# A change to a kernel

A Trainium2 kernel in Tile for eight cores. Each change is traced through the code before it is run; then its result is given, and at the end why.

## The inputs

From the reference program:

~~~python
D_MODEL = 1024
BATCH = 1
SEQ = 512
DEPTH = 1
PLE_DIM = 256
D_FF = 2816
GM_HEADS = 4
GM_HEAD_DIM = 128
GM_WIDTH = GM_HEADS * GM_HEAD_DIM
GM_CHUNK = 128
DN_HEADS = 4
DN_HEAD_DIM = 128
DN_WIDTH = DN_HEADS * DN_HEAD_DIM
DN_CHUNK = 64
N_DIR = 2
CONV_WIDTH = 5
MIX_WIDTH = GM_WIDTH + DN_WIDTH
EPS = 1e-6
SPLITS = (GM_WIDTH, 2 * GM_WIDTH, 2 * GM_WIDTH + 3 * DN_WIDTH, 2 * GM_WIDTH + 4 * DN_WIDTH,
          2 * GM_WIDTH + 4 * DN_WIDTH + N_DIR * DN_HEADS)
IN_COLS = 2 * GM_WIDTH + 4 * DN_WIDTH + 2 * N_DIR * DN_HEADS
kernel_name = 'hybrid_gmlp_gdn_macaron_encoder'
_drawn_inputs = setup_float32
def setup_float32(seed: int = 0) -> dict:
    key = jax.random.key(0)
    ks = jax.random.split(key, 32)
    f32 = jnp.float32
    L = DEPTH
    def nrm(i, shape, scale):
        return jax.random.normal(ks[i], shape, f32) * scale
    def gain(i, shape):
        return 1.0 + nrm(i, shape, 0.05)
    x = nrm(0, (BATCH, SEQ, D_MODEL), 1.0)
    p = nrm(1, (DEPTH, BATCH, SEQ, PLE_DIM), 1.0)
    a_log = jnp.log(jax.random.uniform(ks[13], (L, N_DIR, DN_HEADS), f32, 1.0, 16.0))
    dt = jnp.exp(jax.random.uniform(ks[14], (L, N_DIR, DN_HEADS), f32, math.log(1e-3), math.log(1e-1)))
    dt_bias = dt + jnp.log(-jnp.expm1(-dt))
    return {
        'x': x,
        'p': p,
        'ffn1_norm': gain(2, (L, D_MODEL)),
        'ffn1_w_gate': nrm(3, (L, D_MODEL, D_FF), D_MODEL ** -0.5),
        'ffn1_w_up': nrm(4, (L, D_MODEL, D_FF), D_MODEL ** -0.5),
        'ffn1_w_down': nrm(5, (L, D_FF, D_MODEL), D_FF ** -0.5),
        'mix_norm': gain(6, (L, D_MODEL)),
        'w_in': nrm(7, (L, D_MODEL, IN_COLS), D_MODEL ** -0.5),
        'gm_ln_g': gain(8, (L, GM_HEADS, GM_HEAD_DIM)),
        'gm_ln_b': nrm(9, (L, GM_HEADS, GM_HEAD_DIM), 0.02),
        'gm_ws': nrm(10, (L, GM_HEADS, GM_CHUNK, GM_CHUNK), GM_CHUNK ** -0.5),
        'gm_bs': 1.0 + nrm(11, (L, GM_HEADS, GM_CHUNK), 0.1),
        'dn_conv_w': nrm(12, (L, CONV_WIDTH, 3 * DN_WIDTH), CONV_WIDTH ** -0.5),
        'dn_a_log': a_log,
        'dn_dt_bias': dt_bias,
        'dn_out_norm': gain(15, (L, DN_HEAD_DIM)),
        'w_out': nrm(16, (L, MIX_WIDTH, D_MODEL), MIX_WIDTH ** -0.5),
        'ffn2_norm': gain(17, (L, D_MODEL)),
        'ffn2_w_gate': nrm(18, (L, D_MODEL, D_FF), D_MODEL ** -0.5),
        'ffn2_w_up': nrm(19, (L, D_MODEL, D_FF), D_MODEL ** -0.5),
        'ffn2_w_down': nrm(20, (L, D_FF, D_MODEL), D_FF ** -0.5),
        'ple_proj': nrm(21, (L, PLE_DIM, D_MODEL), PLE_DIM ** -0.5),
        'ple_norm': gain(22, (L, D_MODEL)),
        'ple_gate_norm': gain(23, (L, D_MODEL)),
        'ple_gate_w': nrm(24, (L, D_MODEL, D_MODEL), D_MODEL ** -0.5),
        'ple_gate_b': nrm(25, (L, D_MODEL), 0.02),
        'final_norm': gain(26, (D_MODEL,)),
    }
def setup_float32(seed=0):
    import zlib
    import numpy as np
    out = dict(_drawn_inputs(seed))
    spreads = {}
    factors = {'gm_ln_g': 3.47,
     'gm_ln_b': 8.0,
     'dn_out_norm': 3.674,
     'ffn2_norm': 3.811,
     'ple_norm': 10.168,
     'ple_gate_norm': 25.493,
     'ple_gate_b': 60.864}
    for name, (base, spread) in spreads.items():
        noise = np.random.default_rng([zlib.crc32(name.encode()), seed]).standard_normal(out[name].shape)
        drawn = base * np.exp(spread * noise) if base else spread * noise
        out[name] = __import__('jax').numpy.asarray(drawn.astype(out[name].dtype))
    for name, factor in factors.items():
        out[name] = (out[name] * factor).astype(out[name].dtype)
    return out
def setup_inputs():
    return {k: jnp.asarray(v).astype(jnp.bfloat16) for k, v in setup_float32(0).items()}
~~~

## The kernel

This version passes the check below. Parts that the changes do not touch are left out, as marked.

~~~python
import ml_dtypes
import numpy as np
import concourse.bass as bass
from concourse import mybir
AF = mybir.ActivationFunctionType
OP = mybir.AluOpType
BF = mybir.dt.bfloat16
F32 = mybir.dt.float32
I32 = mybir.dt.int32
GROUPS = [list(range(8))]
EPS = 1e-6
RB_MAGIC = 1597463007.0
def input_shard_spec():
    head = ("core_a", "core_b")
# ... lines 15 to 34 left out
        before = (i[:, None] <= i[None, :]) if d == 0 else (i[:, None] >= i[None, :])
        strict = before & (i[:, None] != i[None, :])
        slots = [np.where(before, 0.0, -1e30), np.where(strict, 0.0, -1e30)]
        for hf in range(2):
            slots.append(before[hf * 64 + p64, :].astype(np.float64))
        for hf in range(2):
# ... lines 41 to 53 left out
        bts.append(np.concatenate(slots, axis=1))
# ... lines 55 to 62 left out
def kernel(tc, ins, outs):
    nc = tc.nc
    pid = nc.partition_id()
    head = pid // 2
# ... lines 67 to 72 left out
    tabc = nc.inline_tensor(cf_np, name="tabc")
    def after(dep, on):
        tc.add_manual_dep(
            dep.ins, on.ins.name,
            mybir.DependencyInfo(mybir.DependencyClass.Sync, mybir.DependencyReason.DATA),
            reason="order",
        )
    with tc.sbuf_pool(name="sb", bufs=1) as pool, tc.psum_pool(name="ps", bufs=8) as pp:
        cur = [pool]
        def T(name, shape, dt=BF, tag=None, bufs=None, pl=None):
            kw = {}
            if tag:
                kw = dict(tag=tag, bufs=bufs or 1)
            return (pl or cur[-1]).tile(shape, dt, name=name, **kw)
        def open_pool(name):
            cm = tc.tile_pool(name=name, bufs=1, reuse_waits="tile")
            cur.append(cm.__enter__())
            return cm
        def close_pool(cm):
            cur.pop()
            cm.__exit__(None, None, None)
        def PS(name, dt=F32):
            return pp.tile([128, 512 if dt == F32 else 1024], dt, name=name, tag="bank")
        V, S, G, PE, SY = nc.vector, nc.scalar, nc.gpsimd, nc.tensor, nc.sync
        every0 = [T(f"every0_{i}", [128, 8, 4, 64]) for i in range(2)]
        every1 = [T(f"every1_{i}", [128, 8, 4, 64]) for i in range(2)]
        every2 = every0
        gall = T("gall", [128, 8, 1, 16])
        PIECES = ((0, 4), (4, 2), (6, 2))
        rs1 = [T(f"rs1_{i}", [128, 8, n, 64]) for i, (_, n) in enumerate(PIECES)]
        rs2 = rs1
        yrecv = T("yrecv", [128, 8, 2, 64])
        shared = [*[t[:] for t in every0], *[t[:] for t in every1], gall[:], yrecv[:], *[t[:] for t in rs1]]
        with tc.collective(replica_groups=GROUPS, shared_outs=shared, sems=16) as cc, \
# ... lines 107 to 116 left out
            xown = T("xown", [64, 1024])
            SY.dma_start(out=xown[:], in_=ins["x"][0])
            identt = T("identt", [128, 128])
# ... lines 120 to 127 stand in the diff
            def load_ffn(g_, u_, d_, which):
                r = []
                if g_ is not None:
                    r.append(SY.dma_start(out=g_[:], in_=ins[f"ffn{which}_w_gate"][0].rearrange("(k p) c -> p k c", p=128)))
                r.append(SY.dma_start(out=u_[:], in_=ins[f"ffn{which}_w_up"][0].rearrange("(k p) c -> p k c", p=128)))
                wd = ins[f"ffn{which}_w_down"][0]
                r.append(SY.dma_start(out=d_[:, 0:2, :], in_=wd[0:256, :].rearrange("(k p) c -> p k c", p=128)))
                r.append(SY.dma_start(out=d_[0:96, 2, :], in_=wd[256:352, :]))
                return r
            ones = T("ones", [128, 128])
            V.memset(ones[:], 1.0)
# ... lines 139 to 141 left out
            V.memset(epst[:], EPS)
            nhalf = T("nhalf", [128, 4], F32)
            V.memset(nhalf[:], -0.5)
            halfid = T("halfid", [128, 128])
            V.tensor_scalar(halfid[:], ident, 0.5, None, OP.mult)
            LNEXP, EXPTANH, SILU, GELU = "natural_log_exp_and_others", "exp_and_others", "silu_and_others", "gelu_apprx_tanh_and_others"
            table = S.preload_act_table_set
            def newton(v, n, name, iters=2):
                y0 = T(name + "_y0", [128, n], I32)
                V.tensor_scalar(y0[:], v.bitcast(I32), -0.5, RB_MAGIC, OP.mult, OP.add)
# ... lines 152 to 155 left out
                for it in range(iters):
                    t = T(f"{name}_t{it}", [128, n], F32)
                    yn = T(f"{name}_y{it + 1}", [128, n], F32)
                    if n == 1:
                        V.tensor_scalar(t[:], y, y, hv[:], OP.mult, OP.mult)
                        V.tensor_scalar(yn[:], t[:], 1.5, y, OP.add, OP.mult)
# ... lines 162 to 167 left out
            def rsqrt_act(src, n, scale, name):
                l = T(name + "_l", [128, n], F32)
                S.activation(l[:], src, AF.Ln, bias=epst[:], scale=scale)
                y = T(name + "_y", [128, n], F32)
                S.activation(y[:], l[:], AF.Exp, scale=-0.5)
                return y[:]
            def norm_T(parts, gcol, tag, out, before=None, wait=None, dest=None):
# ... lines 175 to 177 left out
                def sums(d0, n):
                    for k in range(d0, d0 + n):
                        PE.matmul(pn[:, 0:64], ones[:], sq[:, k, :], start=k == 0, stop=k == 7)
                for i, (hp, d0, n) in enumerate(parts):
# ... lines 182 to 187 left out
                    S.activation(sq[:, d0:d0 + n, :].rearrange("p k t -> p (k t)"), hp, AF.Square)
# ... lines 189 to 194 left out
                G.tensor_tensor(out[:, 6:8, :], hg[:, 6:8, :], y.unsqueeze(1).to_broadcast([128, 2, 64]), OP.mult)
# ... lines 196 to 199 left out
                if dest:
                    gather(dest[1][:], out[:, 4:8, :])
                return r
# ... lines 203 to 209 stand in the diff
                    cs = slice(d0 * 64, (d0 + n) * 64)
                    S.activation(hi[:, cs], hp, AF.Copy)
# ... lines 212 to 224 stand in the diff
            for dm in load_ffn(None, w1u, w1d, 1):
                after(dm, n0op)
            cols_r = T("cols_r", [40, 128])
            SY.dma_start(out=cols_r[0:8, :], in_=ins["mix_norm"][0].rearrange("(k p) -> k p", p=128))
            SY.dma_start(out=cols_r[8:16, :], in_=ins["ffn2_norm"][0].rearrange("(k p) -> k p", p=128))
            SY.dma_start(out=cols_r[16:24, :], in_=ins["ple_gate_norm"][0].rearrange("(k p) -> k p", p=128))
            SY.dma_start(out=cols_r[24:25, :], in_=ins["dn_out_norm"][0:1, :])
            for i in range(3):
                SY.dma_start(out=cols_r[25 + 5 * i:30 + 5 * i, :], in_=ins["dn_conv_w"][0, :, bass.ds(head * 128 + 512 * i, 128)])
            sc = T("sc", [128, 16])
            SY.dma_start(out=sc[:, 0:8], in_=ins["dn_a_log"][:, :, :].rearrange("o a b -> o (a b)").partition_broadcast(128).rearrange("p o d -> p (o d)"))
            SY.dma_start(out=sc[:, 8:16], in_=ins["dn_dt_bias"][:, :, :].rearrange("o a b -> o (a b)").partition_broadcast(128).rearrange("p o d -> p (o d)"))
            wi = ins["w_in"][0].rearrange("(k p) c -> p k c", p=128)
            wab16 = T("wab16", [128, 8, 16])
            SY.dma_start(out=wab16[:], in_=wi[:, :, 3072:3088])
            wz = T("wz", [128, 5, 8, 128])
            for j, off in enumerate((1536, 1024, 2048)):
                SY.dma_start(out=wz[:, j, :, :], in_=wi[:, :, bass.ds(head * 128 + off, 128)])
            tb = T("tb", [128, NB])
# ... lines 244 to 267 stand in the diff
            scf = T("scf", [128, 16], F32)
            ea = T("ea", [128, 8], F32)
# ... lines 270 to 272 left out
            idq = T("idq", [128, 4, 128])
            idc = T("idc", [128, 4, 64])
            def setup1():
                pc = PS("pc", BF)
                PE.transpose(pc[:, 0:40], cols_r[:], ident[0:40, 0:40])
                V.tensor_copy(colv[:], pc[:, 0:40])
                G.tensor_copy(idq[:], ident.unsqueeze(1).to_broadcast([128, 4, 128]))
                for hf in range(2):
                    hs = slice(hf * 64, (hf + 1) * 64)
                    G.tensor_copy(idc[hs, :, :], ident[hs, hs].unsqueeze(1).to_broadcast([64, 4, 64]))
                for j in range(15):
                    V.tensor_scalar(diag[:, j, :], ident, colv[:, 25 + j:26 + j], None, OP.mult)
                V.tensor_copy(scf[:], sc[:])
                for j in range(3):
                    G.memset(zp[j][:, 0:2], 0.0)
                    G.memset(zp[j][:, 514:516], 0.0)
                G.memset(ysend[:, :, 1, :], 0.0)
# ... lines 290 to 315 stand in the diff
                    if dk not in pds:
# ... lines 317 to 335 stand in the diff
                for r in range(8):
                    PE.matmul(pr[:, o:o + n * 64], halfid[:], recv[piece][:, r, :, :].rearrange("p a b -> p (a b)"),
                              start=False, stop=r == 7, skip_group_check=True)
            def reduce_norm(recv, prs, gcol, tag, out, wrhs, nw2, dest):
                parts = [(prs[0][:, 0:256], 0, 4), (prs[1][:, 0:256], 4, 4)]
                norm_T(parts, gcol, tag, out, lambda i: reduce_piece(recv, prs, i),
# ... lines 342 to 348 stand in the diff
            wout, plew, gw = T("wout", [128, 8, 1024]), T("plew", [128, 2, 1024]), T("gw", [128, 8, 1024])
# ... lines 350 to 355 stand in the diff
                          start=dk % 4 == 0, stop=False, skip_group_check=True)
            S.activation(ea[:], scf[:, 0:8], AF.Exp)
            n1 = T("n1", [128, 8, 64])
            h1p = reduce_norm(rs1, pr1, mixg, "m", n1, None, 0, every1)
            pw = PS("pw", BF)
            PE.transpose(pw[:, 0:128], ws_r[:], ident)
            pab = PS("pab")
            for hf in range(2):
                for k in range(8):
                    PE.matmul(pab[hf * 64:(hf + 1) * 64, 0:16], n1[:, k, :], wab16[:, k, :], start=k == 0, stop=k == 7)
            ab = T("ab", [128, 16], F32)
            V.tensor_tensor(ab[:, 0:8], pab[:, 0:8], scf[:, 8:16], OP.add)
# ... lines 368 to 375 left out
            V.scalar_tensor_tensor(sp[:], ab[:], 0.0, lab[:], OP.max, OP.add)
# ... lines 377 to 381 left out
            V.tensor_tensor(ghl[64:128, 0, :], gv16[64:128, :], ghl[64:128, 0, :], OP.subtract)
            gather(gall[:], ghl[:])
# ... lines 384 to 399 stand in the diff
                if j not in pz:
                    pz[j] = [PS(f"pz{j}a"), PS(f"pz{j}b")]
                for k in ks:
                    for hf in range(2):
                        PE.matmul(pz[j][hf][:, 0:256], wz[:, j, k, :], every1[k // 4][:, 4 * hf:4 * hf + 4, k % 4, :], start=k == 0, stop=k == 7)
            def zevac(j):
                r = V.tensor_copy(zp[j][:, 2:258], pz[j][0][:, 0:256])
                S.activation(zp[j][:, 258:514], pz[j][1][:, 0:256], AF.Copy)
                return r
            rows, pcv = [None] * 3, [None] * 3
            def conv(j, cs):
# ... lines 411 to 417 left out
            def silu2(j):
                rows[j] = T(f"rows{j}", [128, 4, 128])
                tw = T("tw", [128, 512], F32, tag="tw", bufs=2)
                S.activation(tw[:], pcv[j][:], AF.Tanh, scale=0.5)
                V.scalar_tensor_tensor(rows[j][:].rearrange("p c d -> p (c d)"), tw[:], 1.0, pcv[j][:], OP.add, OP.mult)
            def l2(r, nm):
                ss = l2_acts(r, nm)
                return l2_rest(r, nm, ss)
            def l2_acts(r, nm):
                jk = T("l2j" + nm, [128, 128], F32)
                ss = T("l2r" + nm, [128, 4], F32)
                for c in (2, 3):
                    S.activation(jk[:], r[:, c, :], AF.Square, accum_out=ss[:, c:c + 1])
                return ss
            def l2_rest(r, nm, ss):
                sq = T("l2s" + nm, [128, 2, 128], F32)
                V.tensor_tensor(sq[:], r[:, 0:2, :], r[:, 0:2, :], OP.mult)
                V.tensor_reduce(ss[:, 0:2], sq[:], mybir.AxisListType.X, OP.add)
                v = T("l2v" + nm, [128, 4], F32)
                V.tensor_scalar(ss[:], ss[:], 4 * EPS, None, OP.add)
                G.tensor_tensor(v[:], ss[:], nhalf[:], OP.pow)
                return v[:]
            def b4(col4):
                return col4.unsqueeze(2).to_broadcast([128, 4, 128])
            def scale4(out, in_, col4):
                for c in range(4):
                    V.tensor_scalar(out[:, c, :], in_[:, c, :], col4[:, c:c + 1], None, OP.mult)
# ... lines 445 to 458 left out
            for hf in range(2):
                gh = gs[:, 0, :].rearrange("p (c h) -> p h c", h=2)[:, hf, :]
                bh = gs[:, 1, :].rearrange("p (c h) -> p h c", h=2)[:, hf, :]
                for slot, (lhs, rhs) in enumerate(((Mh[hf], gh), (ones[:], gh), (Eh[hf], bh))):
                    PE.matmul(pgc[:, slot * 4:slot * 4 + 4], lhs, rhs, start=hf == 0 and slot == 0, stop=hf == 1, skip_group_check=True)
# ... lines 464 to 469 left out
            V.tensor_tensor(E5[:, 3, :], E5[:, 0, :], E5[:, 2, :], OP.add)
# ... lines 471 to 475 left out
            def decay(withb, slot, nm):
                pe = PS(nm)
                mask = tb[:, slot * 128:(slot + 1) * 128].unsqueeze(1).to_broadcast([128, 4, 128])
                PE.matmul(pe[:].rearrange("p (c m) -> p c m", c=4), ident, mask, start=True, stop=False, skip_group_check=True)
                for c in range(4):
                    o = pe[:, c * 128:(c + 1) * 128]
                    for hf in range(2):
                        PE.matmul(o, gb[:, 2 * c + hf, :], Mh[hf], start=False, stop=hf == 1 and not withb, skip_group_check=True)
                    if withb:
                        for hf in range(2):
                            PE.matmul(o, gb[:, 8 + 2 * c + hf, :], Eh[hf], start=False, stop=hf == 1, skip_group_check=True)
# ... lines 487 to 490 left out
            conv(0, range(4))
            pe2 = decay(True, 1, "e2")
            silu2(0)
            krow = rows[0]
            rk = l2(krow, "k")
# ... lines 496 to 501 stand in the diff
            nkb, kdc = T("nkb", [128, 4], F32), T("kdc", [128, 4], F32)
            V.scalar_tensor_tensor(nkb[:], rk, -1.0, beG, OP.mult, OP.mult)
            V.tensor_tensor(kdc[:], rk, ekd, OP.mult)
            DTc = T("DTc", [128, 4, 64])
            for hf in range(2):
                G.tensor_copy(DTc[hf * 64:(hf + 1) * 64, :, :], DTb[hf * 64:(hf + 1) * 64, :, hf * 64:(hf + 1) * 64])
            kd, R = T("kd", [128, 4, 128]), T("R", [128, 4, 256])
            G.tensor_tensor(kd[:], krow[:], b4(kdc[:]), OP.mult)
            G.tensor_tensor(R[:, :, 128:256], krow[:], b4(nkb[:]), OP.mult)
            DT7 = T("DT7", [128, 4, 128])
            G.tensor_tensor(DT7[:], DTb[:], tb[:, 768:896].unsqueeze(1).to_broadcast([128, 4, 128]), OP.mult)
# ... lines 513 to 516 left out
            S.activation(knT[:], pk[:], AF.Copy)
            pdb = PS("pdb", BF)
            for c in range(4):
                for hf in range(2):
                    ps_, pe_ = hf * 64, hf * 64 + 64
                    PE.transpose(pdb[ps_:pe_, 512 + c * 64:512 + (c + 1) * 64], DTc[ps_:pe_, c, :], ident[ps_:pe_, ps_:pe_])
            def lev(l):
                return tb[:, 896 + l * 64:896 + (l + 1) * 64].unsqueeze(1).to_broadcast([128, 4, 64])
            D1, D2, D0 = T("D1", [128, 4, 64]), T("D2", [128, 4, 64]), T("D0", [128, 4, 64])
            V.scalar_tensor_tensor(D2[:], DTc[:], -1.0, lev(1), OP.mult, OP.mult)
            V.scalar_tensor_tensor(D1[:], DTc[:], -1.0, lev(0), OP.mult, OP.mult)
# ... lines 528 to 533 stand in the diff
                for k in range(8):
                    PE.matmul(pv[:, c * 128:(c + 1) * 128], n2h[:, k, 2 * c:2 * c + 2, :].rearrange("p s t -> p (s t)"), wz[:, 3, k, :], start=k == 0, stop=k == 7)
            f_pv(0)
# ... lines 537 to 546 left out
            V.tensor_tensor(XY1[:, 0], XY1[:, 0], idc[:], OP.add)
            V.tensor_tensor(NTl[2][:], pkc3, D2[:], OP.mult)
            V.tensor_tensor(XY1[:, 1], pkc3, D1[:], OP.mult)
            V.tensor_tensor(XY1[:, 1], XY1[:, 1], idc[:], OP.add)
            V.scalar_tensor_tensor(NT[:], pkc3, -1.0, DTc[:], OP.mult, OP.mult)
            f_pv(1)
            conv(2, range(4))
            for l in range(3, 7):
                G.tensor_tensor(NTl[l][:], NT[:], lev(l - 1), OP.mult)
# ... lines 556 to 561 left out
            rqs, rqe = T("rqs", [128, 4], F32), T("rqe", [128, 4], F32)
# ... lines 563 to 576 left out
            def f_gl():
# ... lines 578 to 580 left out
                V.scalar_tensor_tensor(gl12[:, 0:1], gl[:, 1:2], fcol, gl12[:, 2:3], OP.mult, OP.add)
                V.scalar_tensor_tensor(gl12[:, 1:2], gl[:, 2:3], fcol, gl12[:, 3:4], OP.mult, OP.add)
# ... lines 583 to 589 left out
            def f_d7():
                for c in range(4):
                    PE.transpose(pdb[:, c * 128:(c + 1) * 128], DT7[:, c, :], ident)
                S.activation(D7[:].rearrange("p c m -> p (c m)"), pdb[:, 0:512], AF.Copy)
            def f_n7():
                V.scalar_tensor_tensor(N7[:], bank("pkk")[:].rearrange("p (c m) -> p c m", c=4), -1.0, D7[:], OP.mult, OP.mult)
            def f_stats():
# ... lines 597 to 600 left out
                V.tensor_scalar(lr[:], mv[:, :, 1], EPS, None, OP.add)
                G.tensor_tensor(lr[:], lr[:], nhalf[:, 0:2], OP.pow)
            def f_ln():
                for c in range(2):
                    V.tensor_scalar(vt[:, c, :], gv[:, c * 128:(c + 1) * 128], mv[:, c, 0:1], lr[:, c:c + 1], OP.subtract, OP.mult)
                G.tensor_tensor(vt[:], vt[:], lng[:].unsqueeze(1).to_broadcast([128, 2, 128]), OP.mult)
                G.tensor_tensor(vln[:], vt[:], lnb_[:].unsqueeze(1).to_broadcast([128, 2, 128]), OP.add)
            def f_puu(ks):
                for k in ks:
                    PE.matmul(bank("puu")[:, 0:256], wz[:, 4, k, :], n2h[:, k, :, :], start=k == 0, stop=k == 7)
            def f_kd():
                V.tensor_scalar(kdf[:], kd[:], fcol, None, OP.mult)
# ... lines 613 to 621 stand in the diff
                V.tensor_tensor(rqe[:], rqs[:], eG, OP.mult)
            def zevac_s(j):
                for hf in range(2):
                    S.activation(zp[j][:, 2 + 256 * hf:258 + 256 * hf], pz[j][hf][:, 0:256], AF.Copy)
            def f_pq():
                for c in range(4):
                    PE.matmul(bank("pq")[:, c * 128:(c + 1) * 128], rows[1][:, c, :], dQ[:, c, :], start=True, stop=True)
                S.activation(qnT[:], bank("pq")[:], AF.Copy)
# ... lines 630 to 634 left out
            def z1(*ks):
                return lambda: zproj(1, ks)
            def call(f, *a):
# ... lines 638 to 651 stand in the diff
            for l in range(2, 7):
                P = [None, None]
                p2s = [None, None]
                for s_ in range(2):
                    p1 = PS(f"inv_p{l}{s_}")
                    for i, c in enumerate(CH[s_]):
# ... lines 658 to 666 stand in the diff
                    p2 = p2s[s_]
# ... lines 668 to 683 stand in the diff
                pZ = PS(f"pZ{s_}")
                PE.matmul(pZ[:, 0:256], ident, idq[:, 0:2, :].rearrange("p c m -> p (c m)"), start=True, stop=False, skip_group_check=True)
                for i, c in enumerate(CH[s_]):
                    for hs in hvs:
                        os_ = slice(64 - hs.start, 128 - hs.start)
                        PE.matmul(pZ[os_, i * 128 + hs.start:i * 128 + hs.stop], N7[hs, c, os_], XY[s_][hs, 1, i, :], start=False, stop=True, skip_group_check=True)
                for i, c in enumerate(CH[s_]):
                    for hs in hvs:
                        PE.matmul(pt[hs, i * 256:(i + 1) * 256], XY[s_][hs, 1, i, :], R[hs, c, :], start=True, stop=True)
                tR, ZT = tRs[s_], ZTs[s_] = T(f"tR{s_}", [128, 2, 256]), T(f"ZT{s_}", [128, 2, 128])
                if s_ == 0:
                    V.tensor_copy(ZT[:].rearrange("p c m -> p (c m)"), pZ[:, 0:256])
                    S.activation(tR[:].rearrange("p c d -> p (c d)"), pt[:], AF.Copy)
# ... lines 697 to 703 stand in the diff
                for i in range(2):
                    PE.matmul(pu[:, i * 256:(i + 1) * 256], ZTs[s_][:, i, :], tRs[s_][:, i, :], start=True, stop=True)
                if s_ == 0:
# ... lines 707 to 714 stand in the diff
            def nwc(c):
                return un[where[c][0]][:, where[c][1], 1, :]
            pst = PS("pst")
            PE.matmul(pst[:, 0:128], kdf[:, 0, :], uc(0), start=True, stop=False)
            PE.matmul(pst[:, 0:128], kdb[:, 3, :], uc(3), start=False, stop=True)
            s1 = T("s1", [128, 128])
            S.activation(s1[:], pst[:, 0:128], AF.Copy)
            pA = PS("pA")
            AT = T("AT", [128, 2, 128])
            for i, (cf_, cb_) in enumerate(((1, 2), (2, 1))):
                o = pA[:, i * 128:(i + 1) * 128]
                PE.matmul(o, nwc(cf_), kdf[:, cf_, :], start=True, stop=False)
                PE.matmul(o, nwc(cb_), kdb[:, cb_, :], start=False, stop=True)
            for i in range(2):
                V.scalar_tensor_tensor(AT[:, i, :], identf, gl12[:, i:i + 1], pA[:, i * 128:(i + 1) * 128], OP.mult, OP.add)
            S.activation(gu[:], bank("puu")[:, 0:256], AF.Gelu_apprx_tanh)
            f_pqk()
            def step(nm, i, s_in, cf_, cb_):
                ps_ = PS(nm)
                o = ps_[:, 0:128]
                PE.matmul(o, kdf[:, cf_, :], uc(cf_), start=True, stop=False)
                PE.matmul(o, kdb[:, cb_, :], uc(cb_), start=False, stop=False)
                PE.matmul(o, AT[:, i, :], s_in[:], start=False, stop=True)
# ... lines 738 to 750 stand in the diff
                PE.matmul(psv[:, cs], vln[:, c, :], wsT[:], start=True, stop=False)
                PE.matmul(psv[:, cs], onerow[:], bs_r[:], start=False, stop=True)
            V.tensor_scalar(QF[:].rearrange("p c m -> p (c m)"), pQ[:, 128:512], fcol, None, OP.mult)
            s3 = step("st3", 1, s2, 2, 1)
            V.tensor_scalar(QB[:].rearrange("p c m -> p (c m)"), pQ[:, 0:384], bcol, None, OP.mult)
            poi, poo = PS("poi"), PS("poo")
            for c in (1, 2):
                cs = slice((c - 1) * 128, c * 128)
                PE.matmul(poi[:, cs], uc(c), QKT[:, c, :], start=True, stop=False)
                PE.matmul(poi[:, cs], (s1 if c == 1 else s2)[:], QF[:, c - 1, :], start=False, stop=False)
                PE.matmul(poi[:, cs], (s2 if c == 1 else s1)[:], QB[:, c, :], start=False, stop=True)
            for i, c in enumerate((0, 3)):
# ... lines 763 to 765 left out
            V.tensor_tensor(ysend[:, bass.ds(dirn * 4, 4), 1, :], gu[:].rearrange("p (s t) -> p s t", s=4),
                            psv[:, 0:256].rearrange("p (s t) -> p s t", s=4), OP.mult)
            V.tensor_copy(ysend[:, 2:6, 0, :], poi[:, 0:256].rearrange("p (s t) -> p s t", s=4))
            S.activation(ysend[:].rearrange("p (c e) j t -> p c e j t", e=2)[:, 0:4:3, :, 0, :],
                         poo[:, 0:256].rearrange("p (c e t) -> p c e t", c=2, e=2), AF.Copy)
            table(LNEXP)
            alltoall(yrecv[:], ysend[:])
            close_pool(pm)
            pf = open_pool("pf")
            late = []
            late.append(SY.dma_start(out=wout[:], in_=ins["w_out"][0].rearrange("(k p) c -> p k c", p=128)))
            late += load_ffn(w2g, w2u, w2d, 2)
            late.append(SY.dma_start(out=plew[:], in_=ins["ple_proj"][0].rearrange("(k p) c -> p k c", p=128)))
            late.append(SY.dma_start(out=gw[:], in_=ins["ple_gate_w"][0].rearrange("(k p) c -> p k c", p=128)))
            for tl, nm in ((plen, ins["ple_norm"][0:1, :]), (fin, ins["final_norm"].rearrange("(o d) -> o d", o=1))):
                for hf in range(2):
# ... lines 782 to 787 stand in the diff
            pT = T("pT", [128, 2, 64])
            V.tensor_copy(pT[:].rearrange("p k t -> p (k t)"), pp_[:, 0:128])
            ph = [PS("pha"), PS("phb")]
            for i in range(2):
                PE.matmul(ph[i][:, 0:256], ident, h1hi[:, i * 256:(i + 1) * 256], start=True, stop=False, skip_group_check=True)
                PE.matmul(ph[i][:, 0:256], ident, h1lo[:, i * 256:(i + 1) * 256], start=False, stop=False, skip_group_check=True)
# ... lines 794 to 797 left out
            warm(h1hi[:], 3, "y")
            yr = yrecv[:].rearrange("p (h e) j t -> p h e j t", e=2)
            osum = T("osum", [128, 4, 64], F32)
            V.tensor_tensor(osum[:], yr[:, :, 0, 0, :], yr[:, :, 1, 0, :], OP.add)
            ygm = T("ygm", [128, 4, 64])
            V.tensor_tensor(ygm[:], yr[:, :, 0, 1, :], yr[:, :, 1, 1, :], OP.add)
            osq = T("osq", [128, 4, 64])
            S.activation(osq[:], osum[:], AF.Square)
            oog = T("oog", [128, 256], F32)
            V.tensor_tensor(oog[:], osum[:].rearrange("p h t -> p (h t)"), og[:], OP.mult)
            pos = PS("pos")
            PE.matmul(pos[:, 0:256], ones[:], osq[:].rearrange("p h t -> p (h t)"), start=True, stop=True)
# ... lines 810 to 812 left out
            def wo(part, i):
                for dk in range(4 * i, 4 * i + 4):
                    for kt in range(4 * part, 4 * part + 4):
                        rhs = ygm[:, kt, :] if kt < 4 else ydn[:, kt - 4, :]
                        PE.matmul(ph[i][:, dk % 4 * 64:(dk % 4 + 1) * 64], wout[:, kt, dk * 128:(dk + 1) * 128], rhs,
                                  start=False, stop=kt == 7, skip_group_check=True)
            wo(0, 0)
            wo(0, 1)
            n2 = T("n2", [128, 8, 64])
            php = [(ph[0][:, 0:256], 0, 4), (ph[1][:, 0:256], 4, 4)]
# ... lines 823 to 829 stand in the diff
            PE.matmul(pes[:, 0:1], cf[:, 128:256], es[:], start=True, stop=True)
            ev, er = T("er_v", [128, 1], F32), T("er_y", [128, 1], F32)
            V.tensor_scalar(ev[:], pes[:, 0:1], 1.0 / 1024, EPS, OP.mult, OP.add)
            G.tensor_tensor(er[:], ev[:], nhalf[:, 0:1], OP.pow)
# ... lines 834 to 840 stand in the diff
                PE.matmul(pr2[i][:, 0:256], ident, h2lo[:, i * 256:(i + 1) * 256], start=False, stop=False, skip_group_check=True)
            n3 = T("n3", [128, 8, 64])
            h3p = reduce_norm(rs2, pr2, pleg, "p", n3, h2hi[:], 4, None)
            table(EXPTANH)
# ... lines 845 to 852 left out
            def resid(i):
                for q in (2 * i, 2 * i + 1):
                    for j, part in enumerate((h3hi, h3lo)):
                        for hf in range(2):
                            dk = hf * 4 + q
                            PE.matmul(ph3[i][hf * 64:(hf + 1) * 64, q % 2 * 128:(q % 2 + 1) * 128], part[:, dk * 64:(dk + 1) * 64], ident, start=j == 0, stop=j == 1)
# ... lines 859 to 865 left out
            for i in range(2):
                S.activation(th[:, i, :], pgt[i][:, 0:256], AF.Tanh, scale=0.5)
                V.scalar_tensor_tensor(h4[:, i, :], th[:, i, :], 1.0, eh[:, i * 256:(i + 1) * 256], OP.add, OP.mult)
                V.tensor_tensor(h4[:, i, :], h4[:, i, :], ph3[i][:, 0:256], OP.add)
            for i in range(2):
                S.activation(fj[:, i, :], h4[:, i, :], AF.Square, accum_out=fs[:, i:i + 1])
                PE.matmul(pfr[:, 0:1], cf[:, 128:256], fs[:, i:i + 1], start=i == 0, stop=i == 1)
# ... lines 873 to 889 left out
~~~

## The check

Each version is built for the chip and then run in the instruction-level simulator with its race detector on. The run must end, and the outputs must be finite and agree with the reference within bounds. A version can fail by a data race, a semaphore race, a deadlock, NaN or inf, wrong values, a read of memory that it has not written, or a refusal by the build. The simulator fills memory that was never written with NaN and refuses most reads of bytes that still belong to an earlier tile. Tile gives a tile its slot at its first write; tiles of one tag take their slots in the order in which the code first writes them, while other ready work may be reordered; a deadlock over slots is found when the kernel is built.

## Change 1, to the kernel above

~~~diff
--- before.py
+++ after.py
@@ -120,8 +120,9 @@
             S.dma_start(out=identt[:], in_=tabi[:, :])
             ident = identt[:]
             c0_r = T("c0_r", [8, 128])
-            S.dma_start(out=c0_r[:], in_=ins["ffn1_norm"][0].rearrange("(k p) -> k p", p=128))
+            SY.dma_start(out=c0_r[:], in_=ins["ffn1_norm"][0].rearrange("(k p) -> k p", p=128))
             p1 = open_pool("p1")
+            p1pool = cur[-1]
             w1g, w1u, w1d = T("w1g", [128, 8, 352]), T("w1u", [128, 8, 352]), T("w1d", [128, 3, 1024])
             cur.append(pool)
             SY.dma_start(out=w1g[:], in_=ins["ffn1_w_gate"][0].rearrange("(k p) c -> p k c", p=128))
@@ -203,7 +204,7 @@
             def warm(rhs, n, tag):
                 pwm = PS("warm" + tag)
                 for i in range(n):
-                    PE.matmul(pwm[:], ones[:], rhs, start=True, stop=True)
+                    PE.matmul(pwm[:, 0:rhs.shape[-1]], ones[:], rhs, start=True, stop=True)
             def hilo(parts, tag):
                 hi, lo = T("hi" + tag, [128, 512]), T("lo" + tag, [128, 512])
                 for hp, d0, n in parts:
@@ -212,13 +213,14 @@
                     V.tensor_tensor(lo[:, cs], hp, hi[:, cs], OP.subtract)
                 return hi, lo
             table(LNEXP)
+            warm(ones[:], 20, "i")
+            px = [PS("pxa"), PS("pxb")]
+            for dk in range(8):
+                PE.matmul(px[dk // 4][:, dk % 4 * 64:(dk % 4 + 1) * 64], xown[:, dk * 128:(dk + 1) * 128], ident[0:64, 0:64], start=True, stop=True)
             pc0 = PS("pc0", BF)
             PE.transpose(pc0[:, 0:8], c0_r[:], ident[0:8, 0:8])
             col0 = T("col0", [128, 8], F32)
             V.tensor_copy(col0[:], pc0[:, 0:8])
-            px = [PS("pxa"), PS("pxb")]
-            for dk in range(8):
-                PE.matmul(px[dk // 4][:, dk % 4 * 64:(dk % 4 + 1) * 64], xown[:, dk * 128:(dk + 1) * 128], ident[0:64, 0:64], start=True, stop=True)
             n0 = T("n0", [128, 8, 64])
             n0op = norm_T([(px[0][:, 0:256], 0, 4), (px[1][:, 0:256], 4, 4)], col0[:], "x", n0, dest=every0)
             table(SILU)
@@ -244,24 +246,16 @@
             SY.dma_start(out=tb[:], in_=tabb[bass.ds(dirn, 1)].rearrange("o p f -> (o p) f"))
             tf = T("tf", [128, 2], F32)
             SY.dma_start(out=tf[:], in_=tabf[bass.ds(dirn, 1)].rearrange("o p f -> (o p) f"))
-            for j, off in ((3, 512), (4, 0)):
-                SY.dma_start(out=wz[:, j, :, :], in_=wi[:, :, bass.ds(head * 128 + off, 128)])
             wzg = T("wzg", [128, 8, 512])
             SY.dma_start(out=wzg[:], in_=wi[:, :, 2560:3072])
             cf = T("cf", [128, 256], F32)
-            SY.dma_start(out=cf[:], in_=tabc[:, :])
             ws_r = T("ws_r", [128, 128])
-            SY.dma_start(out=ws_r[:], in_=ins["gm_ws"][0, 0])
             bs_r = T("bs_r", [1, 128])
-            SY.dma_start(out=bs_r[:], in_=ins["gm_bs"][0])
             lng, lnb_ = T("lng", [128, 128]), T("lnb", [128, 128])
-            SY.dma_start(out=lng[:], in_=ins["gm_ln_g"][0].partition_broadcast(128).rearrange("p o d -> p (o d)"))
-            SY.dma_start(out=lnb_[:], in_=ins["gm_ln_b"][0].partition_broadcast(128).rearrange("p o d -> p (o d)"))
             pown = T("pown", [64, 256])
-            SY.dma_start(out=pown[:], in_=ins["p"][0, 0])
             identf = cf[:, 0:128]
             fcol, bcol = tf[:, 0:1], tf[:, 1:2]
-            warm(n0[:].rearrange("p k t -> p (k t)"), 5, "0")
+            warm(n0[:].rearrange("p k t -> p (k t)"), 7, "0")
             colv = T("colv", [128, 40], F32)
             mixg, ffn2g, pleg, outn = colv[:, 0:8], colv[:, 8:16], colv[:, 16:24], colv[:, 24:25]
             diag = T("diag", [128, 15, 128])
@@ -290,26 +284,41 @@
                 V.tensor_scalar(hout[:], outn, 0.5, None, OP.mult)
             hout = T("hout", [128, 1], F32)
             FFW = ((0, 128), (128, 128), (256, 96))
-            def ffn(mov, wg, wu, wd, dests, tag, mid=None):
+            def merge_tail(wg, wu, eng, tag, pl):
+                wm = T("wm" + tag, [128, 8, 192], pl=pl)
+                for o, w_, a, n in ((0, wg, 256, 64), (128, wg, 320, 32), (64, wu, 256, 64), (160, wu, 320, 32)):
+                    eng.tensor_copy(wm[:, :, o:o + n], w_[:, :, a:a + n])
+                return wm
+            def ffn(mov, wg, wu, wd, wm, dests, tag, mid=None):
                 hT = T("hT" + tag, [128, 3, 512])
-                sgs = []
-                pgs = [PS(f"pg{tag}{f}") for f in range(3)]
+                SG = lambda i: T(f"sg{tag}{i}", [128, 512], F32, tag="sg", bufs=3, pl=pool)
+                pgs = [PS(f"pg{tag}{f}") for f in range(2)]
                 for kh in range(2):
-                    for f, (o, m) in enumerate(FFW):
+                    for f in range(2):
                         for k in range(4 * kh, 4 * kh + 4):
-                            PE.matmul(pgs[f][0:m, :], wg[:, k, o:o + m], mov(k), start=k == 0, stop=k == 7)
-                for f, (o, m) in enumerate(FFW):
-                    sg = T(f"sg{tag}{f}", [128, 512], F32, tag="sg", bufs=3, pl=pool)
-                    S.activation(sg[0:m, :], pgs[f][0:m, :], AF.Silu)
-                    sgs.append(sg)
-                table(LNEXP)
+                            PE.matmul(pgs[f][:], wg[:, k, f * 128:(f + 1) * 128], mov(k, 0, 8), start=k == 0, stop=k == 7)
+                sgs = [SG(0), SG(1)]
+                for f in range(2):
+                    S.activation(sgs[f][:], pgs[f][:], AF.Silu)
+                pA, pB, sA = PS("pA" + tag), PS("pB" + tag), SG(2)
                 if mid:
                     mid()
-                for f, (o, m) in enumerate(FFW):
+                for k in range(8):
+                    PE.matmul(pA[:], wm[:, k, 0:128], mov(k, 0, 8), start=k == 0, stop=k == 7)
+                S.activation(sA[64:128, :], pA[0:64, :], AF.Silu)
+                V.tensor_tensor(hT[0:64, 2, :], sA[64:128, :], pA[64:128, :], OP.mult)
+                for k in range(8):
+                    for hf in range(2):
+                        PE.matmul(pB[hf * 64:(hf + 1) * 64, 0:256], wm[:, k, 128:192], mov(k, 4 * hf, 4 * hf + 4), start=k == 0, stop=k == 7)
+                for hf in range(2):
+                    S.activation(sA[hf * 64 + 32:hf * 64 + 64, 0:256], pB[hf * 64:hf * 64 + 32, 0:256], AF.Silu)
+                    V.tensor_tensor(hT[64:96, 2, hf * 256:(hf + 1) * 256], sA[hf * 64 + 32:hf * 64 + 64, 0:256], pB[hf * 64 + 32:hf * 64 + 64, 0:256], OP.mult)
+                table(LNEXP)
+                for f in range(2):
                     pu = PS(f"pu{tag}{f}")
                     for k in range(8):
-                        PE.matmul(pu[0:m, :], wu[:, k, o:o + m], mov(k), start=k == 0, stop=k == 7)
-                    V.tensor_tensor(hT[0:m, f, :], sgs[f][0:m, :], pu[0:m, :], OP.mult)
+                        PE.matmul(pu[:], wu[:, k, f * 128:(f + 1) * 128], mov(k, 0, 8), start=k == 0, stop=k == 7)
+                    V.tensor_tensor(hT[:, f, :], sgs[f][:], pu[:], OP.mult)
                 snds = [T(f"snd{tag}{piece}", [128, 8, n, 64], tag=f"snd{piece}", pl=pool) for piece, (_, n) in enumerate(PIECES)]
                 pds = {}
                 def down(dk, fs):
@@ -317,19 +326,20 @@
                         pds[dk] = PS(f"pd{tag}{dk}")
                     for f in fs:
                         m = FFW[f][1]
-                        PE.matmul(pds[dk][:], wd[0:m, f, dk * 128:(dk + 1) * 128], hT[0:m, f, :], start=f == 0, stop=f == 2)
+                        PE.matmul(pds[dk][:], wd[0:m, f, dk * 128:(dk + 1) * 128], hT[0:m, f, :], start=f == 0, stop=f == 1)
                 for dk in range(3):
-                    down(dk, (0, 1))
+                    down(dk, (0, 2))
                 for piece, (d0, n) in enumerate(PIECES):
                     for q in range(n):
                         dk = d0 + q
-                        down(dk, (2,) if dk < 3 else (0, 1, 2))
+                        down(dk, (1,) if dk < 3 else (0, 2, 1))
                         src = pds[dk][:].rearrange("p (s t) -> p s t", s=8)
                         if q % 2:
-                            S.activation(snds[piece][:, :, q, :], src, AF.Copy)
+                            ev = S.activation(snds[piece][:, :, q, :], src, AF.Copy)
                         else:
                             V.tensor_copy(snds[piece][:, :, q, :], src)
                     alltoall(dests[piece][:], snds[piece][:])
+                return ev
             def reduce_piece(recv, prs, piece):
                 d0, n = PIECES[piece]
                 pr, o = prs[d0 // 4], (d0 % 4) * 64
@@ -342,7 +352,8 @@
                        (lambda: warm(wrhs, nw2, "s" + tag)) if nw2 else None, dest)
                 return parts
             cur.pop()
-            ffn(lambda k: every0[k // 4][:, :, k % 4, :], w1g, w1u, w1d, rs1, "a", setup1)
+            wm1 = merge_tail(w1g, w1u, V, "1", p1pool)
+            lastev = ffn(lambda k, a, b: every0[k // 4][:, a:b, k % 4, :], w1g, w1u, w1d, wm1, rs1, "a", setup1)
             close_pool(p1)
             plate = open_pool("plate")
             w2g, w2u, w2d = T("w2g", [128, 8, 352]), T("w2u", [128, 8, 352]), T("w2d", [128, 3, 1024])
@@ -350,6 +361,17 @@
             plen, fin = T("plen", [128, 512]), T("fin", [128, 512])
             gb_r = T("gb_r", [1, 1024])
             cur.append(pool)
+            mids = []
+            for j, off in ((3, 512), (4, 0)):
+                mids.append(SY.dma_start(out=wz[:, j, :, :], in_=wi[:, :, bass.ds(head * 128 + off, 128)]))
+            mids.append(SY.dma_start(out=cf[:], in_=tabc[:, :]))
+            mids.append(SY.dma_start(out=ws_r[:], in_=ins["gm_ws"][0, 0]))
+            mids.append(SY.dma_start(out=bs_r[:], in_=ins["gm_bs"][0]))
+            mids.append(SY.dma_start(out=lng[:], in_=ins["gm_ln_g"][0].partition_broadcast(128).rearrange("p o d -> p (o d)")))
+            mids.append(SY.dma_start(out=lnb_[:], in_=ins["gm_ln_b"][0].partition_broadcast(128).rearrange("p o d -> p (o d)")))
+            mids.append(SY.dma_start(out=pown[:], in_=ins["p"][0, 0]))
+            for dm in mids:
+                after(dm, lastev)
             pr1 = [PS("pr1a"), PS("pr1b")]
             for dk in range(8):
                 PE.matmul(pr1[dk // 4][:, dk % 4 * 64:(dk % 4 + 1) * 64], xown[:, dk * 128:(dk + 1) * 128], ident[0:64, 0:64],
@@ -384,16 +406,8 @@
             table(EXPTANH)
             h1hi, h1lo = hilo(h1p, "1")
             V.tensor_copy(wsT[:], pw[:, 0:128])
-            pzg = PS("pzg")
-            for hh in range(4):
-                for k in range(8):
-                    PE.matmul(pzg[:, hh * 64:(hh + 1) * 64], wzg[:, k, hh * 128:(hh + 1) * 128], n1[:, k, :], start=k == 0, stop=k == 7)
-            warm(n1[:].rearrange("p k t -> p (k t)"), 1, "1")
-            zg = T("zg", [128, 256], F32)
-            S.activation(zg[:], pzg[:, 0:256], AF.Tanh, scale=0.5)
+            warm(n1[:].rearrange("p k t -> p (k t)"), 3, "1")
             og = T("og", [128, 256], F32)
-            V.scalar_tensor_tensor(og[:], zg[:], 1.0, pzg[:, 0:256], OP.add, OP.mult)
-            G.tensor_scalar(og[:], og[:], hout[:], None, OP.mult)
             pm = open_pool("pm")
             pz = {}
             def zproj(j, ks):
@@ -496,6 +510,10 @@
             dexp(DTb, pe2)
             pe1 = decay(False, 0, "e1")
             zproj(2, range(2, 8))
+            pzg = PS("pzg")
+            for hh in range(4):
+                for k in range(8):
+                    PE.matmul(pzg[:, hh * 64:(hh + 1) * 64], wzg[:, k, hh * 128:(hh + 1) * 128], n1[:, k, :], start=k == 0, stop=k == 7)
             V.tensor_copy(n2h[:, 4:8].rearrange("p k s t -> p s k t"), every1[1][:, bass.ds(dirn * 4, 4), :, :])
             dK, dQ, dE = T("dK", [128, 4, 128]), T("dQ", [128, 4, 128]), T("dE", [128, 4, 128])
             scale4(dK, idq, rk)
@@ -528,6 +546,10 @@
             zevac(2)
             V.scalar_tensor_tensor(D0[:], pdb[:, 512:768].rearrange("p (c m) -> p c m", c=4), -1.0, lev(6), OP.mult, OP.mult)
             dexp(DT, pe1)
+            zg = T("zg", [128, 256], F32)
+            S.activation(zg[:], pzg[:, 0:256], AF.Tanh, scale=0.5)
+            V.scalar_tensor_tensor(og[:], zg[:], 1.0, pzg[:, 0:256], OP.add, OP.mult)
+            G.tensor_scalar(og[:], og[:], hout[:], None, OP.mult)
             table(GELU)
             pv = PS("pv")
             def f_pv(c):
@@ -613,9 +635,15 @@
                 V.tensor_scalar(kdb[:], kd[:], bcol, None, OP.mult)
             qs = {}
             def f_qa():
-                qs["ss"] = l2_acts(rows[1], "q")
+                jk = T("l2jq", [128, 128], F32)
+                ss = qs["ss"] = T("l2rq", [128, 4], F32)
+                for c in range(4):
+                    S.activation(jk[:], rows[1][:, c, :], AF.Square, accum_out=ss[:, c:c + 1])
             def f_qb():
-                qs["rq"] = l2_rest(rows[1], "q", qs["ss"])
+                ss, v = qs["ss"], T("l2vq", [128, 4], F32)
+                V.tensor_scalar(ss[:], ss[:], 4 * EPS, None, OP.add)
+                G.tensor_tensor(v[:], ss[:], nhalf[:], OP.pow)
+                qs["rq"] = v[:]
             def f_qn():
                 V.tensor_scalar(rqs[:], qs["rq"], 128.0 ** -0.5, None, OP.mult)
                 scale4(dQ, idq, rqs[:])
@@ -638,14 +666,14 @@
                 return lambda: f(*a)
             fa = {2: (z1(0, 1), f_kd, f_gl),
                   3: (z1(4, 5), call(f_rows, 2), f_rv),
-                  4: (call(conv, 1, (0, 1)), f_n7, f_stats),
+                  4: (call(conv, 1, (0, 1)), f_n7),
                   5: (call(f_puu, range(4)), call(f_rows, 1)),
-                  6: (f_qb, f_ln)}
+                  6: (f_stats,)}
             fb = {2: (z1(2, 3), f_gv, call(f_tw, 2)),
                   3: (z1(6, 7), call(zevac_s, 1), f_pkk, f_d7),
                   4: (call(conv, 1, (2, 3)), call(f_tw, 1)),
                   5: (call(f_puu, range(4, 8)), f_qa),
-                  6: ()}
+                  6: (f_qb,)}
             CH = ((0, 3), (1, 2))
             hvs = [slice(hf * 64, (hf + 1) * 64) for hf in range(2)]
             XY = [XY1[:, :, 0:4:3, :], XY1[:, :, 1:3, :]]
@@ -658,9 +686,8 @@
                         for hs in hvs:
                             PE.matmul(p1[hs, i * 64:(i + 1) * 64], NTl[l][hs, c, :], XY[s_][hs, 0, i, :], start=True, stop=True)
                     p2 = p2s[s_] = PS(f"inv_q{l}{s_}")
-                    PE.matmul(p2[:, 0:256].rearrange("p (j c m) -> p j c m", j=2, c=2), ident, XY[s_], start=True, stop=False, skip_group_check=True)
                     P[s_] = T(f"P{l}{s_}", [128, 2, 64], tag=f"P{s_}", bufs=2)
-                    V.tensor_copy(P[s_][:].rearrange("p c m -> p (c m)"), p1[:, 0:128])
+                    S.activation(P[s_][:].rearrange("p c m -> p (c m)"), p1[:, 0:128], AF.Copy)
                 for fn in fa[l]:
                     fn()
                 for s_ in range(2):
@@ -668,16 +695,18 @@
                     for i in range(2):
                         for hs in hvs:
                             if l < 6:
-                                PE.matmul(p2[hs, i * 64:(i + 1) * 64], XY[s_][hs, 1, i, :], P[s_][hs, i, :], start=False, stop=True, skip_group_check=True)
-                            PE.matmul(p2[hs, 128 + i * 64:128 + (i + 1) * 64], P[s_][hs, i, :], XY[s_][hs, 1, i, :], start=False, stop=True, skip_group_check=True)
+                                PE.matmul(p2[hs, i * 64:(i + 1) * 64], XY[s_][hs, 1, i, :], P[s_][hs, i, :], start=True, stop=True)
+                            PE.matmul(p2[hs, 128 + i * 64:128 + (i + 1) * 64], P[s_][hs, i, :], XY[s_][hs, 1, i, :], start=True, stop=True)
                     XYn = T(f"XY{l}{s_}", [128, 2, 2, 64], tag=f"XY{s_}", bufs=2)
+                    p24 = p2[:, 0:256].rearrange("p (j c m) -> p j c m", j=2, c=2)
                     if l < 6:
-                        S.activation(XYn[:].rearrange("p j c m -> p (j c m)"), p2[:, 0:256], AF.Copy)
+                        V.tensor_tensor(XYn[:], p24, XY[s_], OP.add)
                     else:
-                        S.activation(XYn[:, 1].rearrange("p c m -> p (c m)"), p2[:, 128:256], AF.Copy)
+                        V.tensor_tensor(XYn[:, 1], p24[:, 1], XY[s_][:, 1], OP.add)
                     XY[s_] = XYn[:]
                 for fn in fb[l]:
                     fn()
+            f_qn()
             tRs, ZTs = [None, None], [None, None]
             for s_ in range(2):
                 pt = PS(f"pt{s_}")
@@ -697,7 +726,7 @@
                 else:
                     S.activation(ZT[:].rearrange("p c m -> p (c m)"), pZ[:, 0:256], AF.Copy)
                     V.tensor_copy(tR[:].rearrange("p c d -> p (c d)"), pt[:])
-            f_qn()
+            f_ln()
             un = [T(f"un{s_}", [128, 2, 2, 128]) for s_ in range(2)]
             for s_ in range(2):
                 pu = PS(f"sol{s_}")
@@ -707,8 +736,9 @@
                     S.activation(un[s_][:].rearrange("p c j d -> p (c j d)"), pu[:], AF.Copy)
                 else:
                     V.tensor_copy(un[s_][:].rearrange("p c j d -> p (c j d)"), pu[:])
-            scale4(dE, idq, rqe[:])
             f_pq()
+            for c in range(4):
+                S.activation(dE[:, c, :], idq[:, c, :], AF.Copy, scale=rqe[:, c:c + 1])
             where = {0: (0, 0), 3: (0, 1), 1: (1, 0), 2: (1, 1)}
             def uc(c):
                 return un[where[c][0]][:, where[c][1], 0, :]
@@ -738,13 +768,13 @@
                 so = T(nm + "s", [128, 128])
                 S.activation(so[:], o, AF.Copy)
                 return so
+            s2 = step("st2", 0, s1, 1, 2)
             pQ = PS("pQ")
             QF, QB = T("QF", [128, 3, 128]), T("QB", [128, 3, 128])
             for c in (1, 2, 0, 3):
                 cs = slice(c * 128, (c + 1) * 128)
                 PE.matmul(pQ[:, cs], rows[1][:, c, :], dE[:, c, :], start=True, stop=False)
                 PE.matmul(pQ[:, cs], nwc(c), QKT[:, c, :], start=False, stop=True)
-            s2 = step("st2", 0, s1, 1, 2)
             psv = PS("psv")
             for c in range(2):
                 cs = slice(c * 128, (c + 1) * 128)
@@ -782,6 +812,7 @@
                     late.append(SY.dma_start(out=tl[hf * 64:(hf + 1) * 64, :],
                                  in_=nm[:, hf * 512:(hf + 1) * 512].partition_broadcast(64).rearrange("p o d -> p (o d)")))
             late.append(SY.dma_start(out=gb_r[:], in_=ins["ple_gate_b"][:, :]))
+            wm2 = merge_tail(w2g, w2u, G, "2", None)
             pp_ = PS("ppT", BF)
             for k in range(2):
                 PE.transpose(pp_[:, k * 64:(k + 1) * 64], pown[:, k * 128:(k + 1) * 128], ident[0:64, 0:64])
@@ -823,7 +854,7 @@
             norm_T(php, ffn2g, "f", n2, lambda i: wo(1, i) if i < 2 else None, dest=every2)
             table(SILU)
             h2hi, h2lo = hilo(php, "2")
-            warm(n2[:].rearrange("p k t -> p (k t)"), 4, "2")
+            warm(n2[:].rearrange("p k t -> p (k t)"), 7, "2")
             ej, es = T("er_j", [128, 512], F32), T("er_s", [128, 1], F32)
             S.activation(ej[:], pe_[:], AF.Square, accum_out=es[:])
             pes = PS("pes")
@@ -834,7 +865,7 @@
             eh = T("eh", [128, 512], F32)
             V.tensor_scalar(eh[:], pe_[:], er[:], 0.5, OP.mult, OP.mult)
             G.tensor_tensor(eh[:], eh[:], plen[:], OP.mult)
-            ffn(lambda k: every2[k // 4][:, :, k % 4, :], w2g, w2u, w2d, rs2, "b")
+            ffn(lambda k, a, b: every2[k // 4][:, a:b, k % 4, :], w2g, w2u, w2d, wm2, rs2, "b")
             pr2 = [PS("pr2a"), PS("pr2b")]
             for i in range(2):
                 PE.matmul(pr2[i][:, 0:256], ident, h2hi[:, i * 256:(i + 1) * 256], start=True, stop=False, skip_group_check=True)
~~~

### Trace

1. Diff, in order.
- c0_r's load moves from `S` to `SY`; `p1pool` names the pool p1.
- `warm` writes `pwm[:, 0:rhs.shape[-1]]`; a 20-trip warm on `ones` is added; px precedes pc0.
- Loads of wz slots 3 and 4, cf, ws_r, bs_r, lng, lnb, pown move below FFN 1 and get `after(dm, lastev)`.
- ffn: tail columns 256..351 of gate and up are packed into `wm` [128,8,192]; banks pA, pB, tile sA; down order 0,2,1; it returns `ev`.
- pzg/zg/og move from before `open_pool("pm")` to the decay section; zg lands in pm.
- f_qa squares all four chunks on S; f_qb, f_stats, f_ln, f_qn move.
- Inverse loop: the identity matmul into p2 is dropped and V adds XY; P is copied by S.
- dE is made by S with a scale operand; st2 precedes pQ; wm2 is built by G; warm counts change.

2. Start. `V.memset(ones[:], 1.0)` stands before `warm(ones[:], 20, "i")`, so the operand is written. Width is 128 there and 512 for n0, n1, h1hi and h2hi, all at most one bank. pwm is never read. pc0 and px are separate banks, and `col0` still precedes norm_T.

3. Packing. `(0, wg, 256, 64), (128, wg, 320, 32), (64, wu, 256, 64), (160, wu, 320, 32)` fills wm columns 0-63 with gate 256..319, 64-127 with up 256..319, 128-159 with gate 320..351, and 160-191 with up 320..351. All 192 columns are written. For wm1, `cur` is [pool, p1] after the pop and p1pool is p1, still open until after ffn. Does the V copy of w1u block its own load? The load waits on n0op, which stands in norm_T, earlier than the copies; no cycle.

4. pA. Eight matmuls give pA rows 0-63 gate and 64-127 up. `S.activation(sA[64:128, :], pA[0:64, :], AF.Silu)` moves rows 0-63 to 64-127; starts are 0 and 64. V then multiplies sA[64:128] by pA[64:128] into hT[0:64, 2]: one PSUM input, both inputs starting at partition 64. hT rows 0-63 hold d_ff 256..319.

5. pB. For k=0, hf=0 starts in quadrants 0-1 and hf=1 in quadrants 2-3; k=3 adds in each; k=7 ends. Does the interleaved `start` clear the other half? The Trainium skill's PSUM page makes the zero region the bank times the quadrants written, so the halves are independent. hf=0 uses rank slots 0..3, tokens 0..255; hf=1 slots 4..7. Silu puts gate rows 0-31 at sA[32:64] and rows 64-95 at sA[96:128]; V multiplies with pB[32:64] and pB[96:128] into hT[64:96, 2, 0:256] and 256:512. Those rows are d_ff 320..351 and cover 512 columns.
The second write of sA[96:128] overlaps the bytes that the pA multiply reads; that read comes earlier in the code and Tile orders the write after it. S and V sharing bank pB are serialised by Tile's bank tracking.

6. Down. For dk=0: f=0 starts, f=2 with m=96 adds, later f=1 stops. For dk=5: (0,2,1) in one call, start at 0, stop at 1. For dk=7 the same. `wd[0:96,2]` and `hT[0:96,2]` are fully written. Slots for "bank": pg0, pg1, pc, pA, pB, pu0, pu1, pd0.. are first written in that order, and each of the earlier ones has its last reader before the ninth is wanted: pg0 is released by the Silu. No tile waits on a later instruction. sg has three slots and three tiles per call. The table load of LNEXP stands after the last Silu.

7. Moved loads. `ev` is last set at piece 2, q=1, dk=7, so lastev exists. Does anything between the old and new places read these bytes? setup1 reads cols_r, ident, colv, sc; ffn reads every0, weights, wm. `identf = cf[:, 0:128]` is only a view. pw's transpose of ws_r, f_pv on wz slot 3, f_puu on slot 4, pown's transposes and the cf uses are all below. lastev depends on none of them. Lines 270 to 272 are left out; nothing printed puts a reader there.

8. Remote buffers. Could a peer overwrite every0 while pB still reads it? The core's sends of rs1 follow down, which needs hT[2], hence pB; the next writes of every0 are the gather of n2, after the yrecv exchange. The new reads lie before that chain.

9. pzg. At its first write the printed live banks are e1, pz2a, pz2b and pzg; pk and pdb follow, making six of eight. zevac(2), dexp(DT) and the og operation release four before pv is wanted. n1 and wzg stay in pool. zg and pzg are read by V with one PSUM input; G touches og and hout, both SBUF. Tanh runs under EXPTANH, before `table(GELU)`. og's reader is oog, much later.

10. Inverse loop, l=2: p1 pair, S copies P, fa, then p2. Each 64-column region of p2 gets exactly one matmul with `start=True`, over two row halves. Does a later start destroy the earlier region? Only bits are cleared, not data, and nothing accumulates. `V.tensor_tensor(XYn[:], p24, XY[s_], OP.add)` has one PSUM input, and adds the term that the identity matmul carried. For l=4 the same. For l=6 only columns 128:256 are written and only `p24[:, 1]` is read. XY has two slots: XY at l reads l-1, and its slot is taken at l+1 after that read. p2 now opens after fa, so fewer banks are held than before.

11. q path. rows[1] is made at fa[5], squared at fb[5] for c=0..3, so all four columns of ss are written before f_qb at fb[6]; f_qn follows the loop and writes dQ and rqe, before f_pq and dE. f_stats at fa[6] follows f_gv at fb[2]; f_ln comes before psv's use of vln. The body of f_stats is left out in part.

12. dE: `S.activation(dE[:, c, :], idq[:, c, :], AF.Copy, scale=rqe[:, c:c + 1])`. The ScalarE page of the Trainium skill allows scale as a per-partition [128,1] pointer; rqe is fp32. A Copy with a pointer scale has no printed precedent and remains a small risk. st2 needs s1, AT, kdf, kdb, un: all written above it.

13. wm2. `cur[-1]` is pf, 3072 bytes per partition; the w2g/w2u loads are issued above the copies. Could G stall something the loads need? The exchange of yrecv is issued earlier, and the printed lines give the loads no dependence on later G work; lines 794 to 797 are left out. p1's growth of 3 KiB lies under plate, whose tiles are much larger; pm gains zg and loses the l2sq tile.

14. Weighing: no printed step ends in a fault. The riskiest new access is the sA/pB tail with shifted partitions, closed by hT[64:96] being written for both hf and read as `hT[0:m, f, :]` with m=96. Next are dE's pointer scale and unseen slot pressure. The forecast is a pass.

Verdict before the run: it passes the check (chance of passing: 83 in 100).

### Result

The version passed the check.

## Why change 1 passed

A near version read memory that it had not written, or went out of bounds:

~~~text
concourse.bass_interp.WorkerFailure: Worker process crashed during simulation: 1 (exit code 1), 2 (exit code 1), 3 (exit code 1), 4 (exit code 1), 5 (exit code 1), 6 (exit code 1), 7 (exit code 1), 8 (exit code 1)
Worker 1 raised RuntimeError: Attempt to read data for sbuf tensor w2g_425 (id: 65) accessed memory that's potentially conflicting with
- w1g_130 (line 86, id: 18)
(The other workers' errors are in this exception's `raised`, and on stderr.)
~~~

From that version to this one:

~~~diff
--- before.py
+++ after.py
@@ -803,5 +803,4 @@
             close_pool(pm)
             pf = open_pool("pf")
-            wm2 = merge_tail(w2g, w2u, G, "2", None)
             late = []
             late.append(SY.dma_start(out=wout[:], in_=ins["w_out"][0].rearrange("(k p) c -> p k c", p=128)))
@@ -814,4 +813,5 @@
                                  in_=nm[:, hf * 512:(hf + 1) * 512].partition_broadcast(64).rearrange("p o d -> p (o d)")))
             late.append(SY.dma_start(out=gb_r[:], in_=ins["ple_gate_b"][:, :]))
+            wm2 = merge_tail(w2g, w2u, G, "2", None)
             pp_ = PS("ppT", BF)
             for k in range(2):
~~~

The place that broke in the near version was the new packing of the second FFN's weights. `merge_tail` reads `w2g` and `w2u` through `eng.tensor_copy(wm[:, :, o:o + n], w_[:, :, a:a + n])`, and those tiles are filled only by `late += load_ffn(w2g, w2u, w2d, 2)`. In this version `wm2 = merge_tail(w2g, w2u, G, "2", None)` stands after the load and after the gb_r line, so Tile records the copies as readers of the loaded bytes and makes them wait.

The near version has the same call directly after `pf = open_pool("pf")`, ahead of `late = []`. In code order the copies then read `w2g` before any line writes it. `w2g` lives in plate, opened after `close_pool(p1)`, on bytes that `w1g` held. The message says exactly this: a read of `w2g_425` touched memory "potentially conflicting with" `w1g_130`.

The deciding rule is in the check's text, confirmed by the message: most reads of bytes that still belong to an earlier tile are refused, and a tile owns its slot only from its first write.

For the first FFN, `w1g` and `w1u` are loaded far above `wm1 = merge_tail(w1g, w1u, V, "1", p1pool)`. The other rewritten parts write every byte before reading it: hT rows 0 to 95 of slot 2, and p2 without the identity matmul.

On a chip. No chip run of this version is shown, and a pass in the simulator leaves that open.

The trace in hindsight. The forecast was right. Step 13 decided it: "the w2g/w2u loads are issued above the copies" is the true reason. It tested that order only for a stall, not for an unwritten read, and left lines 794 to 797 open.

Step 6 is loose. It lists the bank order as "pg0, pg1, pc, pA, pB, pu0, pu1": the code has `pA, pB, sA = PS("pA" + tag)...` before `mid()`, but slots go by first write, so pc coming third is right. With pd0 the list has eight, and pd1 is the ninth, reusing pg0, whose reader is the Silu. The step's "each of the earlier ones" holds for the banks before pd0; pd0 itself is evacuated only after pd1 and pd2 are written, which needs no slot of its own back, so the conclusion stands.

The run settles the doubts on dE's pointer scale and the slots. Steps 7, 11 and 13 name left-out lines.

To carry over. When a change adds a compute read of a tile whose load is issued late and whose pool reuses a closed pool's bytes, check that the load stands above the read in code order, since the read takes its order only from writes already traced.
